# A change to a kernel

A Trainium2 kernel in Tile for eight cores. Each change is traced through the code before it is run; then its result is given, and at the end why.

## The reference

~~~python
import math
import jax, jax.numpy as jnp
from jax import lax
import numpy as np
D_MODEL = 1024
BATCH = 1
SEQ = 2048
DEPTH = 1
D_CONV = D_MODEL
CONV_K = 3
D_SSM = D_MODEL
SSM_HEAD_DIM = 64
SSM_HEADS = D_SSM // SSM_HEAD_DIM
SSM_GROUPS = 2
HEADS_PER_GROUP = SSM_HEADS // SSM_GROUPS
D_STATE = 128
SSM_CONV_K = 4
CHUNK = 128
SSM_CONV_DIM = D_SSM + 2 * SSM_GROUPS * D_STATE
D_MIX = D_CONV + D_SSM
IN_COLS = 3 * D_CONV + D_SSM + SSM_CONV_DIM + SSM_HEADS
D_FF = 4 * D_MODEL
EPS = 1e-6
kernel_name = "hybrid_shortconv_ssd_parallel_groups"
def _rmsnorm(x, g):
    xf = x.astype(jnp.float32)
    y = xf * lax.rsqrt(jnp.mean(xf * xf, axis=-1, keepdims=True) + EPS)
    return (y * g.astype(jnp.float32)).astype(x.dtype)
def _causal_depthwise_conv(u, w):
    k, ch = w.shape
    return lax.conv_general_dilated(
        u, w[:, None, :].astype(u.dtype), window_strides=(1,), padding=[(k - 1, 0)],
        dimension_numbers=("NWC", "WIO", "NWC"), feature_group_count=ch)
def _ssd_chunked(x, dt, a, b, c):
    bsz, t = x.shape[:2]
    nc = t // CHUNK
    g, e, p, n = SSM_GROUPS, HEADS_PER_GROUP, SSM_HEAD_DIM, D_STATE
    xdt = (x * dt[..., None]).reshape(bsz, nc, CHUNK, g, e, p)
    adt = (dt * a).reshape(bsz, nc, CHUNK, g, e).transpose(0, 1, 3, 4, 2)
    bc = b.reshape(bsz, nc, CHUNK, g, n)
    cc = c.reshape(bsz, nc, CHUNK, g, n)
    cs = jnp.cumsum(adt, axis=-1)
    mask = jnp.tril(jnp.ones((CHUNK, CHUNK), dtype=bool))
    seg = jnp.where(mask, cs[..., :, None] - cs[..., None, :], -jnp.inf)
    decay_ls = jnp.exp(seg)
    scores = jnp.einsum("bclgn,bcsgn->bcgls", cc, bc)
    m = scores[:, :, :, None] * decay_ls
    y_diag = jnp.einsum("bcgels,bcsgep->bclgep", m, xdt)
    decay_to_end = jnp.exp(cs[..., -1:] - cs)
    states = jnp.einsum("bclgn,bcgel,bclgep->bcgepn", bc, decay_to_end, xdt)
    chunk_decay = jnp.exp(cs[..., -1])
    def step(carry, inp):
        s_c, d_c = inp
        return carry * d_c[..., None, None] + s_c, carry
    init = jnp.zeros((bsz, g, e, p, n), jnp.float32)
    _, prev = lax.scan(step, init, (jnp.moveaxis(states, 1, 0), jnp.moveaxis(chunk_decay, 1, 0)))
    prev = jnp.moveaxis(prev, 0, 1)
    y_off = jnp.einsum("bclgn,bcgepn,bcgel->bclgep", cc, prev, jnp.exp(cs))
    return (y_diag + y_off).reshape(bsz, t, SSM_HEADS, p)
def setup_float32(seed: int = 0) -> dict:
    key = jax.random.key(0)
    ks = jax.random.split(key, 20)
    f32 = jnp.float32
    nrm = lambda k, s, scale: jax.random.normal(k, s, f32) * scale
    gain = lambda k, s: 1.0 + 0.02 * jax.random.normal(k, s, f32)
    x = jax.random.normal(ks[0], (BATCH, SEQ, D_MODEL), f32)
    dt_min, dt_max = 1e-3, 1e-1
    u = jax.random.uniform(ks[6], (DEPTH, SSM_HEADS), f32)
    dt0 = jnp.exp(u * (math.log(dt_max) - math.log(dt_min)) + math.log(dt_min))
    dt_bias = dt0 + jnp.log(-jnp.expm1(-dt0))
    a_log = jnp.log(jax.random.uniform(ks[7], (DEPTH, SSM_HEADS), f32, 1.0, 16.0))
    return {
        "x": x,
        "norm_mix_pre": gain(ks[1], (DEPTH, D_MODEL)),
        "w_in": nrm(ks[2], (DEPTH, D_MODEL, IN_COLS), D_MODEL ** -0.5),
        "conv_a_w": nrm(ks[3], (DEPTH, CONV_K, D_CONV), CONV_K ** -0.5),
        "ssm_conv_w": nrm(ks[4], (DEPTH, SSM_CONV_K, SSM_CONV_DIM), SSM_CONV_K ** -0.5),
        "ssm_conv_b": nrm(ks[5], (DEPTH, SSM_CONV_DIM), 0.02),
        "dt_bias": dt_bias,
        "a_log": a_log,
        "d_skip": gain(ks[8], (DEPTH, SSM_HEADS)),
        "conv_out_norm": gain(ks[9], (DEPTH, D_CONV)),
        "ssm_out_norm": gain(ks[10], (DEPTH, D_SSM)),
        "w_out": nrm(ks[11], (DEPTH, D_MIX, D_MODEL), D_MIX ** -0.5),
        "norm_mix_post": gain(ks[12], (DEPTH, D_MODEL)),
        "norm_mlp_pre": gain(ks[13], (DEPTH, D_MODEL)),
        "w_up": nrm(ks[14], (DEPTH, D_MODEL, D_FF), D_MODEL ** -0.5),
        "w_down": nrm(ks[15], (DEPTH, D_FF, D_MODEL), D_FF ** -0.5),
        "norm_mlp_post": gain(ks[16], (DEPTH, D_MODEL)),
    }
def reference_float32(x, norm_mix_pre, w_in, conv_a_w, ssm_conv_w, ssm_conv_b, dt_bias, a_log, d_skip,
              conv_out_norm, ssm_out_norm, w_out, norm_mix_post, norm_mlp_pre, w_up, w_down,
              norm_mlp_post):
    bsz, t, _ = x.shape
    split_at = [D_CONV, 2 * D_CONV, 3 * D_CONV, 3 * D_CONV + D_SSM,
                3 * D_CONV + D_SSM + SSM_CONV_DIM]
    for i in range(DEPTH):
        h = _rmsnorm(x, norm_mix_pre[i])
        proj = jnp.einsum("btd,de->bte", h, w_in[i])
        x_a, c_a, b_a, z, xbc, dt_raw = jnp.split(proj, split_at, axis=-1)
        y_a = b_a * _causal_depthwise_conv(c_a * x_a, conv_a_w[i])
        y_a = _rmsnorm(y_a, conv_out_norm[i])
        xbc = _causal_depthwise_conv(xbc, ssm_conv_w[i]) + ssm_conv_b[i].astype(xbc.dtype)
        xbc = jax.nn.silu(xbc)
        xs, bs, cs_ = jnp.split(xbc, [D_SSM, D_SSM + SSM_GROUPS * D_STATE], axis=-1)
        xs = xs.reshape(bsz, t, SSM_HEADS, SSM_HEAD_DIM).astype(jnp.float32)
        bs = bs.reshape(bsz, t, SSM_GROUPS, D_STATE).astype(jnp.float32)
        cs_ = cs_.reshape(bsz, t, SSM_GROUPS, D_STATE).astype(jnp.float32)
        dt = jax.nn.softplus(dt_raw.astype(jnp.float32) + dt_bias[i].astype(jnp.float32))
        a = -jnp.exp(a_log[i].astype(jnp.float32))
        y_s = _ssd_chunked(xs, dt, a, bs, cs_) + d_skip[i].astype(jnp.float32)[:, None] * xs
        y_s = y_s.reshape(bsz, t, D_SSM) * jax.nn.silu(z.astype(jnp.float32))
        y_s = _rmsnorm(y_s.reshape(bsz, t, SSM_GROUPS, D_SSM // SSM_GROUPS),
                       ssm_out_norm[i].reshape(SSM_GROUPS, D_SSM // SSM_GROUPS))
        y_s = y_s.reshape(bsz, t, D_SSM).astype(x.dtype)
        mix = jnp.einsum("bte,ed->btd", jnp.concatenate([y_a, y_s], axis=-1), w_out[i])
        x = x + _rmsnorm(mix, norm_mix_post[i])
        h = _rmsnorm(x, norm_mlp_pre[i])
        f = jnp.square(jax.nn.relu(jnp.einsum("btd,df->btf", h, w_up[i])))
        f = jnp.einsum("btf,fd->btd", f, w_down[i])
        x = x + _rmsnorm(f, norm_mlp_post[i])
    return x
_first_inputs = setup_float32
def setup_float32(seed=0):
    import zlib
    import numpy as np
    out = dict(_first_inputs(seed))
    spreads = {}
    factors = {'ssm_conv_b': 3.595,
     'd_skip': 8.0,
     'conv_out_norm': 5.491,
     'ssm_out_norm': 5.501,
     'norm_mix_post': 3.878,
     'norm_mlp_pre': 4.113,
     'norm_mlp_post': 4.954}
    for name, (base, spread) in spreads.items():
        noise = np.random.default_rng([zlib.crc32(name.encode()), seed]).standard_normal(out[name].shape)
        drawn = base * np.exp(spread * noise) if base else spread * noise
        out[name] = __import__('jax').numpy.asarray(drawn.astype(out[name].dtype))
    for name, factor in factors.items():
        out[name] = (out[name] * factor).astype(out[name].dtype)
    return out
_narrow_inputs = setup_float32
def setup_float32(seed=0):
    out = dict(_narrow_inputs(seed))
    wider = {'d_skip': 5.22,
     'conv_out_norm': 4.34,
     'ssm_out_norm': 4.44,
     'norm_mix_post': 3.07,
     'norm_mlp_pre': 3.43,
     'norm_mlp_post': 4.14}
    for name, times in wider.items():
        mean = out[name].mean()
        out[name] = (mean + times * (out[name] - mean)).astype(out[name].dtype)
    return out
_drawn_inputs = setup_float32
def setup_float32(seed=0):
    import zlib
    import numpy as np
    out = dict(_drawn_inputs(seed))
    spreads = {}
    factors = {}
    for name, (base, spread) in spreads.items():
        noise = np.random.default_rng([zlib.crc32(name.encode()), seed]).standard_normal(out[name].shape)
        drawn = base * np.exp(spread * noise) if base else spread * noise
        out[name] = __import__('jax').numpy.asarray(drawn.astype(out[name].dtype))
    for name, factor in factors.items():
        out[name] = (out[name] * factor).astype(out[name].dtype)
    return out
def setup_inputs():
    return {k: jnp.asarray(v).astype(jnp.bfloat16) for k, v in setup_float32(0).items()}
def reference(**inputs):
    out = reference_float32(**{k: v.astype(jnp.float32) for k, v in inputs.items()})
    return jax.tree.map(lambda v: v.astype(jnp.bfloat16), out)
~~~

## The kernel

This version passes the check below.

~~~python
import ml_dtypes
import numpy as np
import concourse.bass as bass
from concourse import mybir
BF = mybir.dt.bfloat16
F32 = mybir.dt.float32
AF = mybir.ActivationFunctionType
ALU = mybir.AluOpType
G8 = [list(range(8))]
EPS = 1e-6
PE = mybir.EngineType.PE
def input_shard_spec():
    return {"x": (None, ("core_a", "core_b", "hbm"), None)}
def kernel(tc, ins, outs):
    nc = tc.nc
    V, S, P, T = nc.vector, nc.scalar, nc.gpsimd, nc.tensor
    pi = np.arange(128)
    blk_d = nc.inline_tensor(np.concatenate([(pi[:, None] % n == pi[None, :] % n) for n in (64, 32)], axis=1).astype(ml_dtypes.bfloat16), name="blk_tab")
    sel_d = nc.inline_tensor(np.eye(8, k=-1).astype(ml_dtypes.bfloat16), name="prev_tab")
    import contextlib
    es = contextlib.ExitStack()
    with es:
        cp = es.enter_context(tc.sbuf_pool(name="cp", bufs=1))
        wp = es.enter_context(tc.sbuf_pool(name="wp", bufs=13))
        e4p = es.enter_context(tc.sbuf_pool(name="e4p", bufs=11))
        e2p = es.enter_context(tc.sbuf_pool(name="e2p", bufs=7))
        sp = es.enter_context(tc.sbuf_pool(name="sp", bufs=3))
        pp = es.enter_context(tc.psum_pool(name="pp", bufs=8))
        es.enter_context(tc.manual_schedule(engines={PE}))
        def psf(shape, dt=F32):
            return pp.tile(shape, dt, name="ps", tag="ps")
        def e4(shape, dt, name):
            return e4p.tile(shape, dt, name=name, tag="e4")
        def e2(shape, dt, name):
            return e2p.tile(shape, dt, name=name, tag="e2")
        warm = e2([128, 512], BF, "warm")
        V.memset(warm[:], 0.0)
        S.preload_act_table_set("natural_log_exp_and_others")
        wps = psf([128, 512])
        def warmup(n):
            for _ in range(n):
                T.matmul(wps[:], lhsT=warm[:, 0:128], rhs=warm[:], start=True, stop=True)
        warmup(5)
        cst = cp.tile([128, 4, 128], BF, name="cst")
        ident, triu, strl, ones = (cst[:, i, :] for i in range(4))
        V.memset(ones, 1.0)
        def mask(out, op, sign):
            return P.affine_select(out=out, in_=ones, compare_op=op, fill=0.0, base=0, pattern=[[-sign, 128]], channel_multiplier=sign)
        mask(ident, ALU.is_equal, 1)
        NS = mybir.DependencyInfo(mybir.DependencyClass.NoSync, mybir.DependencyReason.DATA)
        SY = mybir.DependencyInfo(mybir.DependencyClass.Sync, mybir.DependencyReason.DATA)
        def after(later, earlier, why):
            tc.add_manual_dep(later.ins, earlier.ins.name, NS, reason=why)
        dg = e2([128, 2, 128], BF, "dg")
        sc2 = e2([128, 448], BF, "sc2")
        gm = sc2[:, 0:192].rearrange("p (r c) -> p r c", c=24)
        rrb = sc2[:, 192:448].rearrange("p (c t) -> p c t", c=2)
        a2o = e2([128, 8, 66], F32, "a2o")
        pr = e2([128, 8, 128], BF, "pr")
        a2i = e2([128, 8, 66], F32, "a2i")
        pf = e2([128, 8, 128], BF, "pf")
        prv = pr[:].rearrange("p a b -> p (a b)")
        gath = cp.tile([128, 8, 24], BF, name="gath")
        col = contextlib.ExitStack()
        cc1 = col.enter_context(tc.collective(replica_groups=G8, shared_outs=[gath[:], a2o[:], pr[:]], sems=3))
        xt = cp.tile([128, 2, 1024], BF, name="xt")
        x2d = ins["x"][0]
        prow = cp.tile([108, 128], BF, name="prow")
        for c in range(2):
            nc.sync.dma_start(out=xt[:, c, :], in_=x2d[c * 128:(c + 1) * 128, :])
            if c == 0:
                nc.sync.dma_start(out=prow[0:8, :], in_=ins["norm_mix_pre"][0].rearrange("(t c) -> t c", c=128))
        w_in = ins["w_in"][0].rearrange("(k p) e -> p k e", p=128)
        wz0 = wp.tile([128, 8, 512], BF, name="wz0", tag="w")
        rows, r0 = [], 8
        for nm in ("ssm_conv_w", "ssm_conv_b", "conv_a_w", "conv_out_norm", "norm_mlp_pre"):
            src = ins[nm][0]
            src = src.rearrange("k (t c) -> (k t) c", c=128) if len(src.shape) == 2 else src.rearrange("(t c) -> t c", c=128)
            n = src.shape[0]
            rows.append((prow[r0:r0 + n, :], src))
            r0 += n
        msk = cp.tile([128, 8, 1], BF, name="msk")
        sv = cp.tile([128, 3, 16], BF, name="sv")
        smalls = [(sv[:, i, :], ins[nm][0].partition_broadcast(128)) for i, nm in enumerate(("dt_bias", "a_log"))]
        smalls.append((msk[:, :, 0], sel_d[bass.ds(P.partition_id(), 1), :].partition_broadcast(128)))
        smalls += rows + [(sv[:, 2, :], ins["d_skip"][0].partition_broadcast(128))]
        last = None
        for o, i in smalls:
            d = P.dma_start(out=o, in_=i)
            if last is not None:
                after(d, last, "order of need")
            last = d
        GMP, CW, CB, AW, CON, GML = 0, 8, 56, 68, 92, 100
        gmix = cp.tile([128, 1024], BF, name="gmix")
        gson = cp.tile([128, 1024], BF, name="gson")
        wbc = wp.tile([128, 8, 512], BF, name="wbc", tag="w")
        wdt = cp.tile([128, 8, 16], BF, name="wdt")
        for k in range(0, 4, 2):
            nc.sync.dma_start(out=wz0[:, k:k + 2, :], in_=w_in[:, k:k + 2, 3072:3584])
        nc.sync.dma_start(out=wdt[:], in_=w_in[:, :, 5632:5648])
        for k in range(4, 8, 2):
            nc.sync.dma_start(out=wz0[:, k:k + 2, :], in_=w_in[:, k:k + 2, 3072:3584])
        for k in range(0, 4, 2):
            nc.sync.dma_start(out=wbc[:, k:k + 2, :], in_=w_in[:, k:k + 2, 5120:5632])
        after(mask(triu, ALU.is_ge, -1), last, "loads first")
        after(mask(strl, ALU.is_gt, 1), last, "loads first")
        def wchunk(src, behind=None):
            t = wp.tile([128, 4096], BF, name="w", tag="w")
            v = t[:].rearrange("p (a b) -> p a b", a=src.shape[1])
            d = nc.sync.dma_start(out=v, in_=src)
            if behind is not None:
                tc.add_manual_dep(d.ins, behind.ins.name, SY, reason="queue behind the exchange")
            return v
        def win(c0):
            return wchunk(w_in[:, :, c0:c0 + 512], tabs["send0"])
        w_out = ins["w_out"][0].rearrange("(k p) e -> p k e", p=128)
        w_up = ins["w_up"][0].rearrange("(k p) e -> p k e", p=128)
        w_dn = ins["w_down"][0].rearrange("(k p) e -> p k e", p=128)
        eps = cp.tile([128, 1], F32, name="eps")
        V.memset(eps[:], EPS)
        tabs = {}
        silus = []
        def rsq(out, ss, n, rows=128):
            if "reload" in tabs:
                tabs["rsq"] = S.activation(out, ss, AF.Abs_reciprocal_sqrt, bias=eps[:rows, :], scale=1.0 / n)
                after(tabs["rsq"], tabs["reload"], "table order")
                return tabs["rsq"]
            l = sp.tile(list(out.shape), F32, name="rsl", tag="rsl%d" % out.shape[-1], bufs=3 if out.shape[-1] == 1 else 1)
            ln = S.activation(l[:rows], ss, AF.Ln, bias=eps[:rows, :], scale=1.0 / n)
            tabs["rsq"] = S.activation(out, l[:rows], AF.Exp, scale=-0.5)
            return ln
        junk = cp.tile([128, 1024], BF, name="junk")
        ss1 = cp.tile([128, 2], F32, name="ss1")
        rs1 = cp.tile([128, 2], F32, name="rs1")
        evd, evb = [], []
        hR = e4([128, 8, 256], BF, "hR")
        pc = cp.tile([128, 108], F32, name="pc")
        pt0 = psf([128, 8], BF)
        def par(j):
            return pc[:, j:j + 1]
        for c in range(2):
            for hf in range(2):
                tp = psf([128, 4, 128], BF)
                for k in range(4):
                    kk = hf * 4 + k
                    T.transpose(tp[:, k, :], xt[:, c, kk * 128:(kk + 1) * 128], ident)
                if c == 0 and hf == 0:
                    T.transpose(pt0[:], prow[0:8, :], ident[:8, :8])
                    V.tensor_copy(pc[:, 0:8], pt0[:])
                if c and hf:
                    for k in range(4):
                        e = S.activation(hR[:, 4 + k, 128:256], tp[:, k, :], AF.Copy, scale=par(GMP + 4 + k))
                        evb.append(e)
                    continue
                evd.append(V.tensor_tensor(hR[:, hf * 4:hf * 4 + 4, c * 128:(c + 1) * 128], tp[:],
                                           pc[:, GMP + hf * 4:GMP + hf * 4 + 4].unsqueeze(2).broadcast_to([128, 4, 128]), ALU.mult))
        for c in range(2):
            S.activation(junk[:], xt[:, c, :], AF.Square, accum_out=ss1[:, c:c + 1])
            rsq(rs1[:, c:c + 1], ss1[:, c:c + 1], 1024)
            d = V.tensor_scalar_mul(dg[:, c, :], ident, rs1[:, c:c + 1])
            after(d, evd[2], "tokens first")
        for e in evb:
            after(e, tabs["rsq"], "tokens first")
        zs = e4([128, 2, 1024], BF, "zs")
        zp = [psf([128, 512]) for _ in range(2)]
        def zraw(c, k, k1):
            for kk in range(k, k1):
                T.matmul(zp[c][:], lhsT=hR[:, kk, c * 128:(c + 1) * 128], rhs=wz0[:, kk, :], start=(kk == 0), stop=(kk == 7))
        zraw(0, 0, 3)
        hT = cp.tile([128, 8, 260], BF, name="hT")
        rrow = psf([128, 2, 128])
        def normed():
            for c in range(2):
                T.matmul(rrow[:, c, :], lhsT=ones, rhs=dg[:, c, :], start=True, stop=True)
            S.copy(rrb, rrow[:])
            for c in range(2):
                n = V.tensor_tensor(hT[:, :, 3 + c * 128:131 + c * 128], hR[:, :, c * 128:(c + 1) * 128],
                                    rrb[:, c:c + 1, :].broadcast_to([128, 8, 128]), ALU.mult)
                if c == 0:
                    after(n, hl, "halo first")
                tabs["hT"] = n
        zraw(1, 0, 3)
        ph = psf([128, 1, 3])
        T.matmul(ph[:, 0, :], lhsT=ones, rhs=dg[:, 1, 125:128], start=True, stop=True)
        hal = cp.tile([128, 8, 3], BF, name="hal")
        hl = V.tensor_tensor(hal[:], hR[:, :, 253:256], ph[:].broadcast_to([128, 8, 3]), ALU.mult)
        inc = cc1.remote_dma_broadcast_einops(gath[:], hal[:].rearrange("p a b -> p (a b)"), remote_sem=cc1.sems[0], repeat="R p f -> S p R f")
        for k in range(4, 8, 2):
            d = nc.sync.dma_start(out=wbc[:, k:k + 2, :], in_=w_in[:, k:k + 2, 5120:5632])
            tc.add_manual_dep(d.ins, hl.ins.name, SY, reason="queue behind the exchange")
        tabs["send0"] = hl
        cc1.wait_inc(cc1.sems[0], inc, acquire=[gath[:]])
        normed()
        zraw(0, 3, 5)
        av = cp.tile([128, 16], F32, name="av")
        ae = S.activation(av[:], sv[:, 1, :], AF.Exp)
        after(ae, tabs["rsq"], "tokens first")
        V.tensor_scalar_mul(av[:], av[:], -1.0)
        pd = psf([128, 2, 16])
        for c in range(2):
            for k in range(8):
                T.matmul(pd[:, c, :], lhsT=hR[:, k, c * 128:(c + 1) * 128], rhs=wdt[:, k, :], start=(k == 0), stop=(k == 7))
        dv = cp.tile([128, 2, 16], F32, name="dv")
        dl = cp.tile([128, 2, 16], F32, name="dl")
        dt = cp.tile([128, 2, 16], F32, name="dt")
        adt = cp.tile([128, 2, 16], BF, name="adt")
        for c in range(2):
            dvs = V.scalar_tensor_tensor(dv[:, c, :], pd[:, c, :], rs1[:, c:c + 1], sv[:, 0, :], ALU.mult, ALU.add)
        after(tabs["hT"], dvs, "decay first")
        S.activation(dl[:], dv[:], AF.Abs)
        S.activation(dl[:], dl[:], AF.Exp, scale=-1.0)
        dln = S.activation(dl[:], dl[:], AF.Ln, bias=1.0)
        P.tensor_scalar(dt[:], dv[:], 0.0, 1.0, ALU.max, ALU.mult)
        P.tensor_tensor(dt[:], dt[:], dl[:], ALU.add)
        P.tensor_tensor(adt[:], dt[:], av[:].unsqueeze(1).broadcast_to([128, 2, 16]), ALU.mult)
        V.tensor_tensor(gm, gath[:], msk[:].broadcast_to([128, 8, 24]), ALU.mult)
        with nc.allow_low_precision(reason="one term is not zero"):
            red = V.tensor_reduce(hT[:, :, 0:3], gm.rearrange("p r (k c) -> p k c r", c=3), mybir.AxisListType.X, ALU.add)
        zraw(1, 3, 5)
        zraw(0, 5, 8)
        zraw(1, 5, 8)
        pt = psf([128, 108], BF)
        T.transpose(pt[:], prow[:], ident[:108, :108])
        after(V.tensor_copy(pc[:, 8:108], pt[:, 8:108]), red, "projections first")
        for c in range(2):
            zc = S.activation(zs[:, c, 0:512], zp[c][:], AF.Copy, scale=rs1[:, c:c + 1])
            after(zc, dln, "decay first")
        def proj(wv, col, n0=0, n=259):
            p = psf([128, 512])
            for k in range(8):
                T.matmul(p[:, 0:n], lhsT=wv[:, k, col:col + 128], rhs=hT[:, k, n0:n0 + n], start=(k == 0), stop=(k == 7))
            return p
        bT = cp.tile([128, 4, 256], BF, name="bT")
        xsT = e4([128, 8, 256], BF, "xsT")
        def conv4(p, t, dst):
            a = sp.tile([128, 256], F32, name="cv", tag="cv", bufs=6)
            tap = S.activation(a[:], p[:, 0:256], AF.Identity, bias=par(CB + t), scale=par(CW + t))
            if t in (0, 1):
                after(silus[2 * t], tap, "feed the taps first")
            for k in range(1, 4):
                tabs["tap"] = V.scalar_tensor_tensor(a[:], p[:, k:k + 256], par(CW + 12 * k + t), a[:], ALU.mult, ALU.add)
            sl_ = S.activation(dst, a[:], AF.Silu)
            after(sl_, tabs["exps"], "table order")
            silus.append(sl_)
        pbs = [psf([128, 512]) for _ in range(2)]
        for k0, k1 in ((0, 6), (6, 8)):
            for j in range(2):
                for k in range(k0, k1):
                    T.matmul(pbs[j][:, 0:259], lhsT=wbc[:, k, j * 128:(j + 1) * 128], rhs=hT[:, k, 0:259], start=(k == 0), stop=(k == 7))
        cs = psf([128, 7, 16])
        A, B = adt[:, 0, :], adt[:, 1, :]
        for i, terms in enumerate((
            [(triu, A)], [(triu, B)], [(ones, A)], [(strl, A)],
            [(strl, A), (ones, B)], [(strl, B)], [(ones, A), (ones, B)],
        )):
            for j, (l, r) in enumerate(terms):
                T.matmul(cs[:, i, :], lhsT=l, rhs=r, start=(j == 0), stop=(j == len(terms) - 1))
        ex = cp.tile([128, 7, 16], F32, name="ex")
        S.activation(ex[:], cs[:], AF.Exp)
        dec = [e4([128, 16, 128], BF, "dec%d" % c) for c in range(2)]
        adf = cp.tile([128, 2, 16], F32, name="adf")
        P.tensor_copy(adf[:], adt[:])
        def seg(c, h4):
            sg = psf([128, 4, 128])
            for i in range(4):
                h = h4 * 4 + i
                sl = sp.tile([128, 128], BF, name="sl", tag="sl", bufs=12)
                if i % 2:
                    sv_ = V.tensor_scalar_mul(sl[:], strl, adf[:, c, h:h + 1])
                    if c + h == 1:
                        after(sv_, red, "projections first")
                else:
                    P.tensor_scalar(sl[:], strl, adf[:, c, h:h + 1], 1.0, ALU.mult, ALU.mult)
                T.matmul(sg[:, i, :], lhsT=sl[:], rhs=triu, start=True, stop=True)
            tabs["exps"] = S.activation(dec[c][:, h4 * 4:h4 * 4 + 4, :], sg[:], AF.Exp)
        def zproj(w, hf, c):
            p = psf([128, 512])
            for k in range(8):
                T.matmul(p[:], lhsT=hT[:, k, 3 + c * 128:131 + c * 128], rhs=w[:, k, :], start=(k == 0), stop=(k == 7))
            sl_ = S.activation(zs[:, c, hf * 512:(hf + 1) * 512], p[:], AF.Silu)
            after(sl_, tabs["exps"], "table order")
            silus.append(sl_)
        def xsproj(w, j):
            conv4(proj(w, (j % 4) * 128), j, xsT[:, j, :])
        wx0, wx1, wz1 = win(4096), win(4608), win(3584)
        wl = [[win(o + hf * 512) for o in (0, 1024, 2048)] for hf in range(2)]
        d = nc.sync.dma_start(out=gson[:], in_=ins["ssm_out_norm"][0].partition_broadcast(128))
        tc.add_manual_dep(d.ins, tabs["send0"].ins.name, SY, reason="queue behind the exchange")
        d = nc.sync.dma_start(out=gmix[:], in_=ins["norm_mix_post"][0].partition_broadcast(128))
        tc.add_manual_dep(d.ins, tabs["send0"].ins.name, SY, reason="queue behind the exchange")
        for i in range(8):
            if i in (3, 6):
                pbs.append(proj(wbc, len(pbs) * 128))
            seg(i // 4, i % 4)
        for j in range(4):
            conv4(pbs[j], 8 + j, bT[:, j, :])
        for j in range(4):
            xsproj(wx0, j)
        sl_ = S.activation(zs[:, :, 0:512], zs[:, :, 0:512], AF.Silu)
        after(sl_, silus[3], "scores first")
        silus.append(sl_)
        xsproj(wx1, 4)
        xsproj(wx1, 5)
        scp = psf([128, 4, 128])
        btp = psf([128, 4, 128], BF)
        for c in range(2):
            for g in range(2):
                sl = slice(c * 128, (c + 1) * 128)
                T.matmul(scp[:, c * 2 + g, :], lhsT=bT[:, g, sl], rhs=bT[:, 2 + g, sl], start=True, stop=True)
                T.transpose(btp[:, c * 2 + g, :], bT[:, g, sl], ident)
        scm = cp.tile([128, 4, 128], BF, name="scm")
        V.tensor_tensor(scm[:], scp[:], cst[:, 1:2, :].broadcast_to([128, 4, 128]), ALU.mult)
        btok = cp.tile([128, 4, 128], BF, name="btok")
        S.copy(btok[:], btp[:])
        zproj(wz1, 1, 0)
        xsproj(wx1, 6)
        xsproj(wx1, 7)
        zproj(wz1, 1, 1)
        tabs["reload"] = S.preload_act_table_set("abs_reciprocal_sqrt_and_small")
        for sl_ in silus:
            after(tabs["reload"], sl_, "table order")
        yaT = e4([128, 8, 256], BF, "yaT")
        sqa = e4([128, 8, 256], BF, "sqa")
        yan = e4([128, 8, 256], BF, "yan")
        def conva(j):
            wa, wc, wb = wl[j // 4]
            col = (j % 4) * 128
            pa = proj(wa, col, 1, 258)
            xa = sp.tile([128, 260], BF, name="xa", tag="xa", bufs=2)
            S.copy(xa[:, 0:258], pa[:, 0:258])
            pcx = proj(wc, col, 1, 258)
            u = sp.tile([128, 260], BF, name="u", tag="u", bufs=2)
            uu = V.tensor_tensor(u[:, 0:258], xa[:, 0:258], pcx[:, 0:258], ALU.mult)
            if j == 0:
                after(uu, tabs["tap"], "xs first")
            if j == 3:
                after(uu, tabs["scan"], "scan first")
            yield
            a = sp.tile([128, 256], F32, name="cva", tag="cv", bufs=6)
            tap = S.activation(a[:], u[:, 0:256], AF.Copy, scale=par(AW + j))
            if j == 7:
                after(tap, tabs["ysT"], "out projection first")
            for k in range(1, 3):
                V.scalar_tensor_tensor(a[:], u[:, k:256 + k], par(AW + 8 * k + j), a[:], ALU.mult, ALU.add)
            pb = proj(wb, col, 3, 256)
            V.tensor_tensor(yaT[:, j, :], a[:], pb[:, 0:256], ALU.mult)
            tabs["sqa"] = S.activation(sqa[:, j, :], yaT[:, j, :], AF.Square)
            P.tensor_scalar(yan[:, j, :], yaT[:, j, :], par(CON + j), 1.0, ALU.mult, ALU.mult)
            yield
        cv = [conva(j) for j in range(8)]
        next(cv[0])
        xst = e4([128, 2, 1024], BF, "xst")
        xdt = e4([128, 2, 1024], BF, "xdt")
        xde = {i: e2([128, 1024], BF, "xde%d" % i) for i in (1, 2, 0)}
        xsd = e4([128, 2, 1024], BF, "xsd")
        ez = e4([128, 2, 1024], BF, "ez")
        def hv(t):
            return t.rearrange("p (h q) -> p h q", q=64)
        def hb(t):
            return t.unsqueeze(2).broadcast_to([128, 16, 64])
        V.tensor_copy(a2i[:, :, 64:66], ex[:, 6, :].rearrange("p (a b) -> p a b", b=2))
        V.memset(pf[:, 0, :], 0.0)
        wde = cp.tile([128, 2, 16], F32, name="wde")
        V.tensor_tensor(wde[:], dt[:], ex[:, 4:6, :], ALU.mult)
        for c in range(2):
            tp = psf([128, 1024], BF)
            for j in range(8):
                T.transpose(tp[:, j * 128:(j + 1) * 128], xsT[:, j, c * 128:(c + 1) * 128], ident)
            xd = V.tensor_tensor(hv(xde[1 + c][:]), hv(tp[:]), hb(wde[:, c, :]), ALU.mult)
            S.copy(xst[:, c, :], tp[:])
        for c in range(2):
            xi = V.tensor_tensor(hv(xdt[:, c, :]), hv(xst[:, c, :]), hb(dt[:, c, :]), ALU.mult)
            after(xi, xd, "states first")
        P.tensor_tensor(hv(xde[0][:]), hv(xdt[:, 0, :]), hb(ex[:, 3, :]), ALU.mult)
        for c in range(2):
            P.tensor_tensor(hv(xsd[:, c, :]), hv(xst[:, c, :]), hb(sv[:, 2, :]), ALU.mult)
        for c in range(2):
            for g in range(2):
                d = dec[c][:, g * 8:(g + 1) * 8, :]
                mi = (P if c == 1 else V).tensor_tensor(d, d, scm[:, c * 2 + g:c * 2 + g + 1, :].broadcast_to([128, 8, 128]), ALU.mult)
                if c == 0:
                    after(mi, xd, "states first")
        for c in range(2):
            P.tensor_tensor(hv(ez[:, c, :]), hv(zs[:, c, :]), hb(ex[:, c, :]), ALU.mult)
        sab = e2([128, 1024], BF, "sab")
        def states():
            for g in range(2):
                gs = slice(g * 512, (g + 1) * 512)
                p = psf([128, 512])
                T.matmul(p[:], lhsT=btok[:, g, :], rhs=xde[1][:, gs], start=True, stop=False)
                T.matmul(p[:], lhsT=btok[:, 2 + g, :], rhs=xde[2][:, gs], start=False, stop=True)
                S.copy(a2i[:, g * 4:(g + 1) * 4, 0:64].bitcast(BF), p[:].rearrange("p (a b) -> p a b", b=128))
            inc = cc1.remote_dma_broadcast_einops(a2o[:], a2i[:], remote_sem=cc1.sems[1], rearrange="R p S f -> S p R f")
            tabs["send1"] = cc1.last_trigger
            cc1.wait_inc(cc1.sems[1], inc, acquire=[a2o[:]])
            run = e4([128, 8, 128], F32, "run")
            a2b = a2o[:, :, 0:64].bitcast(BF)
            with tc.high_priority():
                V.tensor_copy(run[:, 1, :], a2b[:, 0, :])
                for k in range(1, 7):
                    for h in range(2):
                        q = slice(h * 64, (h + 1) * 64)
                        sc = V.scalar_tensor_tensor(run[:, k + 1, q], run[:, k, q], a2o[:, k, 64 + h:65 + h], a2b[:, k, q], ALU.mult, ALU.add)
                tabs["scan"] = sc
                S.copy(pf[:, 1:5, :], run[:, 1:5, :])
                S.copy(pf[:, 5:8, :], run[:, 5:8, :])
                inc = cc1.remote_dma_broadcast_einops(pr[:], pf[:], remote_sem=cc1.sems[2], rearrange="R p S f -> S p R f")
                tabs["send2"] = cc1.last_trigger
                cc1.wait_inc(cc1.sems[2], inc, acquire=[pr[:]])
            col.close()
        def substates():
            for g in range(2):
                gs = slice(g * 512, (g + 1) * 512)
                p = psf([128, 512])
                T.matmul(p[:], lhsT=btok[:, g, :], rhs=xde[0][:, gs], start=True, stop=True)
                S.copy(sab[:, gs], p[:])
            P.tensor_tensor(hv(xde[1][:]), hv(prv), hb(ex[:, 2, :]), ALU.mult)
            P.tensor_tensor(sab[:], sab[:], xde[1][:], ALU.add)
        ylz = e4([128, 2, 1024], BF, "ylz")
        def ylocal(c, g):
            gs = slice(g * 512, (g + 1) * 512)
            p = psf([128, 512])
            for i in range(8):
                h = g * 8 + i
                T.matmul(p[:, i * 64:(i + 1) * 64], lhsT=dec[c][:, h, :], rhs=xdt[:, c, h * 64:(h + 1) * 64], start=True, stop=True)
            yy = V.tensor_tensor(ylz[:, c, gs], p[:], xsd[:, c, gs], ALU.add)
            after(yy, tabs["scan"], "scan first")
            P.tensor_tensor(ylz[:, c, gs], ylz[:, c, gs], zs[:, c, gs], ALU.mult)
        ysT = e4([128, 8, 256], BF, "ysT")
        ssy = cp.tile([128, 4], F32, name="ssy")
        rsy = cp.tile([128, 4], F32, name="rsy")
        def yoff(c, g):
            gs = slice(g * 512, (g + 1) * 512)
            p = psf([128, 512])
            T.matmul(p[:], lhsT=bT[:, 2 + g, c * 128:(c + 1) * 128], rhs=(sab[:, gs] if c else prv[:, gs]), start=True, stop=True)
            y = sp.tile([128, 512], BF, name="y", tag="y", bufs=4)
            V.tensor_tensor(y[:], p[:], ez[:, c, gs], ALU.mult)
            V.tensor_tensor(y[:], y[:], ylz[:, c, gs], ALU.add)
            i = c * 2 + g
            S.activation(junk[:, 0:512], y[:], AF.Square, accum_out=ssy[:, i:i + 1])
            rsq(rsy[:, i:i + 1], ssy[:, i:i + 1], 512)
            V.scalar_tensor_tensor(y[:], y[:], rsy[:, i:i + 1], gson[:, gs], ALU.mult, ALU.mult)
            return y
        def ytr(c, g, y):
            tp = psf([128, 4, 128], BF)
            for j in range(4):
                T.transpose(tp[:, j, :], y[:, j * 128:(j + 1) * 128], ident)
            tabs["ysT"] = S.copy(ysT[:, g * 4:(g + 1) * 4, c * 128:(c + 1) * 128], tp[:])
        ys = {}
        for j in range(8):
            for _ in cv[j]:
                pass
            if j == 1:
                states()
                wo = {}
                for i in (2, 3):
                    wo[i] = wchunk(w_out[:, i * 4:(i + 1) * 4, :], tabs["send1"])
            if j == 2:
                ylocal(0, 0)
                substates()
            if j == 3:
                ylocal(0, 1)
            if j == 4:
                ylocal(1, 0)
                next(cv[5])
                ys[0, 0] = yoff(0, 0)
                ys[0, 1] = yoff(0, 1)
            if j == 5:
                ylocal(1, 1)
            if j == 6:
                next(cv[7])
                ys[1, 0] = yoff(1, 0)
                ys[1, 1] = yoff(1, 1)
                ytr(0, 0, ys[0, 0])
                ytr(0, 1, ys[0, 1])
                after(tabs["sqa"], tabs["ysT"], "out projection first")
        for i in (0, 1):
            wo[i] = wchunk(w_out[:, i * 4:(i + 1) * 4, :], tabs["send2"])
        wu = [wchunk(w_up[:, :, i * 512:(i + 1) * 512]) for i in range(8)]
        x2 = [e4([128, 1024], F32, "x2_%d" % c) for c in range(2)]
        h2 = e4([128, 2, 1024], BF, "h2")
        h2T = e4([128, 8, 256], BF, "h2T")
        ssm = cp.tile([128, 2, 2], F32, name="ssm")
        ssh = cp.tile([128, 2, 2], F32, name="ssh")
        st = cp.tile([128, 2, 4], F32, name="st")
        mix = {}
        def mixys(c, hf):
            p = mix[c, hf] = psf([128, 512])
            for j in range(8):
                T.matmul(p[:], lhsT=ysT[:, j, c * 128:(c + 1) * 128], rhs=wo[2 + j // 4][:, j % 4, hf * 512:(hf + 1) * 512],
                         start=(j == 0), stop=(j == 7))
        pya = {}
        def mixya(c, hf, j0=0, j1=8):
            if j0 == 0:
                pya[c, hf] = psf([128, 512])
            p = pya[c, hf]
            q = slice(hf * 512, (hf + 1) * 512)
            for j in range(j0, j1):
                T.matmul(p[:], lhsT=yan[:, j, c * 128:(c + 1) * 128], rhs=wo[j // 4][:, j % 4, q], start=(j == 0), stop=(j == 7))
            if j1 < 8:
                return
            ms = sp.tile([128, 512], F32, name="ms", tag="rl", bufs=2)
            mc = S.copy(ms[:], mix[c, hf][:])
            if c == 1:
                after(mc, tabs["h2"], "tile 0 first")
            V.scalar_tensor_tensor(x2[c][:, q], p[:], ra[:, c:c + 1], ms[:], ALU.mult, ALU.add)
            S.activation(junk[:, 0:512], x2[c][:, q], AF.Square, accum_out=ssm[:, c, hf:hf + 1])
            V.tensor_tensor(x2[c][:, q], x2[c][:, q], gmix[:, q], ALU.mult)
        def mixn(c):
            V.tensor_tensor(st[:, c, 0:1], ssm[:, c, 0:1], ssm[:, c, 1:2], ALU.add)
            rsq(st[:, c, 1:2], st[:, c, 0:1], 1024)
            for hf in range(2):
                q = slice(hf * 512, (hf + 1) * 512)
                V.scalar_tensor_tensor(x2[c][:, q], x2[c][:, q], st[:, c, 1:2], xt[:, c, q], ALU.mult, ALU.add)
                S.activation(junk[:, 0:512], x2[c][:, q], AF.Square, accum_out=ssh[:, c, hf:hf + 1])
            V.tensor_tensor(st[:, c, 2:3], ssh[:, c, 0:1], ssh[:, c, 1:2], ALU.add)
            rsq(st[:, c, 3:4], st[:, c, 2:3], 1024)
            tabs["h2"] = tabs["rsq"]
            V.tensor_scalar_mul(h2[:, c, :], x2[c][:], st[:, c, 3:4])
        def h2tr(c):
            for hf in range(2):
                tp = psf([128, 4, 128], BF)
                for k in range(4):
                    kk = hf * 4 + k
                    T.transpose(tp[:, k, :], h2[:, c, kk * 128:(kk + 1) * 128], ident)
                V.tensor_tensor(h2T[:, hf * 4:hf * 4 + 4, c * 128:(c + 1) * 128], tp[:],
                                pc[:, GML + hf * 4:GML + hf * 4 + 4].unsqueeze(2).broadcast_to([128, 4, 128]), ALU.mult)
        mixys(0, 0)
        mixys(0, 1)
        mixya(0, 0, 0, 7)
        psa = psf([128, 2])
        for c in range(2):
            for j in range(8):
                T.matmul(psa[:, c:c + 1], lhsT=sqa[:, j, c * 128:(c + 1) * 128], rhs=ones[:, 0:1], start=(j == 0), stop=(j == 7))
        ra = cp.tile([128, 2], F32, name="ra")
        rsq(ra[:], psa[:], 1024)
        mixya(0, 0, 7, 8)
        for g in range(2):
            ytr(1, g, ys[1, g])
        mixya(0, 1)
        mixn(0)
        mixys(1, 0)
        mixya(1, 0)
        mixys(1, 1)
        mixya(1, 1, 0, 2)
        h2tr(0)
        mixya(1, 1, 2, 8)
        mixn(1)
        fT = [wp.tile([128, 16, 256], BF, name="fT%d" % i, tag="w") for i in range(2)]
        def up(f0, nf, t0, nt):
            p = psf([128, nf, nt])
            for i in range(nf):
                f = f0 + i
                for k in range(8):
                    T.matmul(p[:, i, :], lhsT=wu[f // 4][:, k, (f % 4) * 128:(f % 4) * 128 + 128], rhs=h2T[:, k, t0:t0 + nt], start=(k == 0), stop=(k == 7))
            r = sp.tile([128, nf, nt], F32, name="rl", tag="rl", bufs=2)
            S.activation(r[:], p[:], AF.Relu)
            V.tensor_tensor(fT[f0 // 16][:, f0 % 16:f0 % 16 + nf, t0:t0 + nt], r[:], r[:], ALU.mult)
        for f in range(0, 16, 4):
            up(f, 4, 0, 128)
        h2tr(1)
        up(16, 4, 0, 128)
        wd = [wchunk(w_dn[:, i * 4:(i + 1) * 4, :]) for i in range(8)]
        for f in range(0, 20, 4):
            up(f, 4, 128, 128)
        for f in range(20, 32, 2):
            up(f, 2, 0, 256)
        so = cp.tile([128, 6, 2], F32, name="so")
        sob = cp.tile([128, 6, 1], BF, name="sob")
        ob = e4([128, 2048], BF, "ob")
        x2p = [e4([128, 1024], F32, "x2p%d" % c) for c in range(2)]
        gmk = e4([128, 768], BF, "gmk")
        blk = e2([128, 2, 128], BF, "blk")
        nc.sync.dma_start(out=blk[:], in_=blk_d[:, :].rearrange("p (a b) -> p a b", a=2))
        pieces = ((0, 64), (64, 64), (128, 32), (160, 32), (192, 32), (224, 32))
        for G, o in ((2, 0), (4, 512)):
            w = 1024 // G
            for g in range(G):
                nc.sync.dma_start(out=gmk[g * 128 // G:(g + 1) * 128 // G, o:o + w],
                                  in_=ins["norm_mlp_post"][0, g * w:(g + 1) * w].partition_broadcast(128 // G))
        for t0, n in pieces:
            w, c, tt = n * 8, t0 // 128, t0 % 128
            for g in range(128 // n):
                nc.sync.dma_start(out=x2p[c][g * n:(g + 1) * n, tt * 8:tt * 8 + w], in_=x2[c][tt:tt + n, g * w:(g + 1) * w])
        ev = [wp.tile([128, 8, 512], BF, name="ev", tag="w") for _ in range(2)]
        ev += [e4([128, 8, 256], BF, "ev") for _ in range(4)]
        nsub = (1, 2, 2, 2, 2, 4)
        fin = contextlib.ExitStack()
        cc2 = fin.enter_context(tc.collective(replica_groups=G8, shared_outs=[e[:] for e in ev], sems=sum(nsub)))
        outv = outs[0][0].rearrange("(r c) f -> c r f", c=256)
        def down_mm(t0, n, p, k0, k1):
            w = n * 8
            for k in range(k0, k1):
                for g in range(128 // n):
                    T.matmul(p[g * n:(g + 1) * n, 0:w], lhsT=fT[k // 16][:, k % 16, t0:t0 + n], rhs=wd[k // 4][:, k % 4, g * w:(g + 1) * w],
                             start=(k == 0), stop=(k == 31), skip_group_check=True)
        def down_fin(i, t0, n, p):
            w, c, o = n * 8, t0 // 128, t0 % 128 * 8
            pb = psf([128, 1])
            T.matmul(pb[:], lhsT=blk[:, int(n == 32), :], rhs=sob[:, i, :], start=True, stop=True)
            rsq(so[:, i, 1:2], pb[:], 1024)
            t = sp.tile([128, 512], F32, name="ot", tag="yl", bufs=2)
            go = 512 if n == 32 else 0
            V.tensor_tensor(t[:, 0:w], p[:, 0:w], gmk[:, go:go + w], ALU.mult)
            src = ob[:, t0 * 8:t0 * 8 + w]
            V.scalar_tensor_tensor(src, t[:, 0:w], so[:, i, 1:2], x2p[c][:, o:o + w], ALU.mult, ALU.add)
            G, m = 128 // n, nsub[i]
            for b in range(m):
                ps = slice(b * 128 // m, (b + 1) * 128 // m)
                sem = cc2.sems[sum(nsub[:i]) + b]
                inc = cc2.remote_dma_broadcast_einops(ev[i][ps], src[ps], remote_sem=sem, repeat="R p f -> S p R f")
                cc2.wait_inc(sem, inc, acquire=[ev[i][ps]])
            for g in range(G):
                (S if i == 5 and g % 2 else nc.sync).dma_start(out=outv[t0:t0 + n, :, g * w:(g + 1) * w], in_=ev[i][g * n:(g + 1) * n])
        prevp = None
        for i, (t0, n) in enumerate(pieces):
            p = psf([128, 512])
            ks = 7 if n == 32 else 4
            down_mm(t0, n, p, 0, ks)
            if prevp:
                down_fin(*prevp)
            down_mm(t0, n, p, ks, 32)
            with nc.allow_low_precision(reason="rounded once, after the fp32 sum"):
                S.activation(junk[:, 0:n * 8], p[:, 0:n * 8], AF.Square, accum_out=sob[:, i, :])
            prevp = (i, t0, n, p)
        down_fin(*prevp)
        fin.close()
~~~

## The check

Each version is built for the chip and then run in the instruction-level simulator with its race detector on. The run must end, and the outputs must be finite and agree with the reference within bounds. A version can fail by a data race, a semaphore race, a deadlock, NaN or inf, wrong values, a read of memory that it has not written, or a refusal by the build. The simulator fills memory that was never written with NaN and refuses most reads of bytes that still belong to an earlier tile. Tile gives a tile its slot at its first write; tiles of one tag take their slots in the order in which the code first writes them, while other ready work may be reordered; a deadlock over slots is found when the kernel is built.

## Change 1, to the kernel above

~~~diff
--- before.py
+++ after.py
@@ -243,10 +243,16 @@
             after(sl_, tabs["exps"], "table order")
             silus.append(sl_)
         pbs = [psf([128, 512]) for _ in range(2)]
-        for k0, k1 in ((0, 6), (6, 8)):
-            for j in range(2):
-                for k in range(k0, k1):
-                    T.matmul(pbs[j][:, 0:259], lhsT=wbc[:, k, j * 128:(j + 1) * 128], rhs=hT[:, k, 0:259], start=(k == 0), stop=(k == 7))
+        early = 4
+        def pb01(j, k, n0, n1):
+            T.matmul(pbs[j][:, n0:n1], lhsT=wbc[:, k, j * 128:(j + 1) * 128], rhs=hT[:, k, n0:n1], start=(k == 0 and n1 == 259), stop=(k == 7), skip_group_check=True)
+        for k in range(early):
+            pb01(0, k, 3, 259)
+        for k in range(early):
+            pb01(0, k, 0, 3)
+        for j, k0, k1 in ((0, early, 6), (1, 0, 6), (0, 6, 8), (1, 6, 8)):
+            for k in range(k0, k1):
+                pb01(j, k, 0, 259)
         cs = psf([128, 7, 16])
         A, B = adt[:, 0, :], adt[:, 1, :]
         for i, terms in enumerate((
~~~

### Trace

1. The diff has one hunk.
 - `early = 4` is a Python constant.
 - `pb01(j, k, n0, n1)` emits one TensorE matmul. It writes `pbs[j][:, n0:n1]` from `wbc[:, k, j*128:(j+1)*128]` and `hT[:, k, n0:n1]`, with start `k == 0 and n1 == 259`, stop `k == 7`, and `skip_group_check=True`.
 - Two loops write `pbs[0]` for k 0..3, first columns 3:259, then columns 0:3.
 - A final loop runs (0, 4, 6), (1, 0, 6), (0, 6, 8), (1, 6, 8) on columns 0:259.
 - No tag, semaphore, DMA or tile shape changes.

2. Coverage of the terms comes first.
 - For j = 0, columns 3:259 receive k = 0, 1, 2, 3 from the first loop, then 4, 5, then 6, 7, which is eight terms. Columns 0:3 receive 0..3 from the second loop, then the same 4..7.
 - For j = 1, the columns 0:259 receive 0..5, then 6, 7.
 - No k repeats and none is missing. Each matmul pairs `wbc[:, k]` with `hT[:, k]`, as in the removed loop, and input and output columns use the same n0:n1, so nothing shifts.

3. Start flags, trip by trip.
 - `pb01(0, 0, 3, 259)`: n1 is 259 and k is 0, so start is true.
 - `pb01(0, 1..3, 3, 259)`: start is false.
 - `pb01(0, 0, 0, 3)`: n1 is 3, so start is false.
 - `pb01(0, 4, 0, 259)`: k is 4, so start is false.
 - `pb01(1, 0, 0, 259)`: start is true.
 - There is therefore one start per bank, and it is the first matmul issued into that bank for the tile.

4. Does `pb01(0, 0, 0, 3)`, which has no start, add to what an earlier tile left in columns 0:3?
 - The Trainium skill's PSUM page states that a starting matmul clears the written bits of the whole 2 KiB bank on the quadrants it writes, whichever bytes it covers. A later matmul without start overwrites where the bit is clear.
 - The output is 128 partitions, so all four quadrants are cleared. `psf([128, 512])` is 2048 bytes, exactly one bank, and columns 0:3 lie in it.
 - The k = 0 start on 3:259 sets bits only on columns 3..258, so 0..2 stay clear. The k = 0 matmul on 0:3 overwrites them and sets their bits, and k = 1..3 add. The old contents are never taken as an addend.

5. Could that start clear bits belonging to a group still open elsewhere?
 - Each `ps` tile takes a bank of its own. `zp[0]`, `zp[1]`, `pd` and `pt` are other tiles, and two live tiles do not share a bank.
 - Inside `pbs[0]` no second start follows, so the sum of columns 3:259 is not dropped. The start for `pbs[1]` clears only its own bank.

6. Does the mixed bit state break `pb01(0, 4, 0, 259)`?
 - By then columns 0..2 were set by the narrow matmuls and 3..258 by the wide ones. All 259 bits are set, so k = 4 adds everywhere.
 - TensorE matmuls start and complete in program order, as the skill's TensorE page states, and all of these use the full array at one row position. No row-tile conflict on the bank arises.

7. The bytes read by the early matmuls.
 - `hT[:, :, 3 + c*128:131 + c*128]` is written in `normed()` for c = 0 (columns 3..130) and c = 1 (131..258). Together they are exactly 3:259 for all eight k, and both are written before this point under the same name.
 - Columns 0:3 are written by `red`, the reduce into `hT[:, :, 0:3]`, which precedes the new code in the text. The narrow matmuls depend on it through Tile's tracking.
 - While a wide matmul runs, `red` may be writing columns 0..2 of the same tile. The byte ranges do not meet: k's row starts at 260*k elements, and the wide read covers offsets 3..258.
 - `wbc` k = 0..3 comes from the earlier two `nc.sync` loads and k = 4..7 from the two queued behind `hl`. All are writes to the same tile before the reads in code order, so they carry waits.

8. Can the new order on the manually scheduled PE queue close a cycle?
 - The early wide matmuls now precede the wait on `red`. `red` needs `gm`, `gath` and `msk`. `gath` is filled by the exchange whose source `hal` came from `ph`, already issued on PE. Nothing before `red` needs a PE instruction placed after the early block.
 - The `pc[:, 8:108]` copy stands after `red` and needs only `pt`, also earlier on PE.
 - Slots: the `ps` first writes still come as `pbs[0]`, `pbs[1]`, `cs`. `pbs[0]` is held no earlier relative to other `ps` tiles, and `pbs[1]` follows with no new tile between. The slot chain is as before.

9. Operand legality.
 - The moving operand `hT[:, k, 3:259]` has 256 columns and starts at an even byte in bf16. The 3-column one equals the width used by `ph`.
 - The PSUM output starts at byte 12, a multiple of 4, and ends at byte 1036, inside the bank. All 128 partitions are used.
 - `skip_group_check=True` is an argument that `down_mm` already passes. It covers a group whose first narrow write has no start.

10. Readers.
 - `conv4(pbs[j], 8 + j, ...)` reads `p[:, 0:256]` and `p[:, k:k + 256]` for k = 1..3, up to column 258. Every column is complete after the (0, 6, 8) and (1, 6, 8) trips, and Tile makes ScalarE and VectorE wait for the last TensorE write to the tile.
 - Later `pbs.append(proj(wbc, len(pbs) * 128))` still sees a length of 2 and then 3, so the weight columns 256 and 384 are unchanged.

11. Weighing.
 - No step leaves a fault standing. The riskiest new access is the startless k = 0 matmul into `pbs[0][:, 0:3]`. It is closed by `start=(k == 0 and n1 == 259)` on the preceding wide matmul, whose zero region is the whole bank.
 - The remaining doubt is whether the simulator's written bits match that bank-wide clear. The forecast is a pass.

Verdict before the run: it passes the check (chance of passing: 88 in 100).

### Result

The version passed the check.

## Why change 1 passed

A near version gave wrong values:

~~~text
AssertionError: relative error 4.124602e-02 > 2e-2
assert 0.04124601993980812 < 0.02
~~~

From that version to this one:

~~~diff
--- before.py
+++ after.py
@@ -246,5 +246,5 @@
         early = 4
         def pb01(j, k, n0, n1):
-            T.matmul(pbs[j][:, n0:n1], lhsT=wbc[:, k, j * 128:(j + 1) * 128], rhs=hT[:, k, n0:n1], start=(k == 0), stop=(k == 7), skip_group_check=True)
+            T.matmul(pbs[j][:, n0:n1], lhsT=wbc[:, k, j * 128:(j + 1) * 128], rhs=hT[:, k, n0:n1], start=(k == 0 and n1 == 259), stop=(k == 7), skip_group_check=True)
         for k in range(early):
             pb01(0, k, 3, 259)
~~~

The place most easily broken is the zero region of `pbs[0]`. The change opens two column ranges in one bank: 3:259 for k 0..3, then 0:3 for k 0..3, then 0:259 for k 4..7. The deciding rule comes from the PSUM skill page: a starting matmul clears the written bits of the whole 2 KiB bank on the quadrants it writes, and a matmul without start overwrites where a bit is clear and adds where it is set.

`start=(k == 0 and n1 == 259)` makes the wide k = 0 matmul the only start in that bank. Columns 0:3 are left clear, so the narrow k = 0 matmul overwrites and k 1..3 add; by k = 4 all 259 bits are set.

The near version had `start=(k == 0)`. Its narrow k = 0 matmul started too and cleared the bits of 3:259. The first later matmul there, k = 4 on 0:259, then overwrote those 256 columns, dropping k 0..3 for the first B projection tile. The message, relative error 4.124602e-02 against 2e-2, is finite and wrong, as a lost partial sum gives. It does not name the columns, but this line is the only difference. No chip run is shown; by the skill page the chip would lose the terms without an error.

The trace in hindsight. The forecast was right. Steps 3 and 4 decided it, with step 5's remark that no second start follows in `pbs[0]`; the near version has exactly that second start. Step 9 is unsupported, though not shown false, where it says the flag "covers a group whose first narrow write has no start" as if the code showed it: the printed code only shows `down_mm` passing `skip_group_check=True`, so its coverage was a guess; the pass shows only that the check accepted the group with the flag set. Step 7's "offsets 3..258" within a row and step 9's bytes 12 and 1036 recount correctly. The doubt in step 11, whether the simulator's bits match the bank-wide clear, is settled for the simulator by the two runs together; the chip is not run.

To carry over. When one PSUM bank's accumulation is split into column ranges that are open at once, check that only the first matmul issued into that bank and quadrants carries start, since a second start makes the other range's next matmul overwrite its partial sum.
